# A change to a kernel

A Trainium2 kernel in raw Bass. Each change is traced through the code before it is run; then its result is given, and at the end why.

## The inputs

From the reference program:

~~~python
D_MODEL = 1024
BATCH = 1
SEQ = 512
DEPTH = 1
N_META = 16
CHUNK = 128
PAD_FRONT = CHUNK - N_META
D_MIX = D_MODEL
RET_HEADS = 4
RET_DK = D_MIX // 2 // RET_HEADS
RET_DV = D_MIX // 2 // RET_HEADS
MLSTM_HEADS = 4
MLSTM_DH = D_MIX // 2 // MLSTM_HEADS
CONV_K = 5
N_EXPERTS = 16
EC_CAPACITY = 2
D_FF = 128 * ((8 * D_MODEL // 3 + 127) // 128)
ROPE_BASE = 10000.0
EPS = 1e-6
NEG = -1e30
RET_QK = RET_HEADS * RET_DK
RET_V = RET_HEADS * RET_DV
ML_W = MLSTM_HEADS * MLSTM_DH
N_GATES = 4 * MLSTM_HEADS
PROJ_SIZES = (RET_QK, RET_QK, RET_V, RET_V, ML_W, ML_W, ML_W, ML_W, N_GATES)
PROJ_COLS = sum(PROJ_SIZES)
SPLIT_AT = tuple(int(s) for s in np.cumsum(PROJ_SIZES)[:-1])
N_MEM = 256
SSD_D_INNER = D_MODEL
SSD_HEAD_DIM = 64
SSD_HEADS = SSD_D_INNER // SSD_HEAD_DIM
SSD_GROUPS = 4
SSD_HEADS_PER_GROUP = SSD_HEADS // SSD_GROUPS
SSD_STATE = 128
SSD_CONV = 4
SSD_CHUNK = 128
SSD_CONV_DIM = SSD_D_INNER + 2 * SSD_GROUPS * SSD_STATE
DIL_HEADS_PER_GROUP = 4
def setup_inputs(seed=0):
    out = dict(first_inputs(seed))
    for name, value in second_inputs(seed + 1).items():
        if name != "x":
            out[name + "_2"] = value
    return out
def setup_inputs(seed=0):
    import zlib
    import numpy as np
    out = dict(_drawn_inputs(seed))
    spreads = {}
    factors = {'conv_b': 3.337,
     'dil_q_norm_w_2': 6.268,
     'dil_k_norm_w_2': 6.015,
     'mem_norm_w_2': 5.351,
     'mem_q_norm_w_2': 7.268,
     'mem_k_norm_w_2': 5.875,
     'ssd_conv_b_2': 8.0,
     'ssd_d_2': 8.0,
     'ssd_norm_w_2': 5.457,
     'norm_ffn_w_2': 3.942}
    for name, (base, spread) in spreads.items():
        noise = np.random.default_rng([zlib.crc32(name.encode()), seed]).standard_normal(out[name].shape)
        drawn = base * np.exp(spread * noise) if base else spread * noise
        out[name] = jnp.asarray(drawn.astype(out[name].dtype))
    for name, factor in factors.items():
        out[name] = (out[name] * factor).astype(out[name].dtype)
    return out
~~~

## The kernel

This version passes the check below. Parts that the changes do not touch are left out, as marked.

~~~python
from contextlib import ExitStack, contextmanager
import concourse.bass as bass
from concourse import mybir
ALU = mybir.AluOpType
ACT = mybir.ActivationFunctionType
F32 = mybir.dt.float32
I32 = mybir.dt.int32
U32 = mybir.dt.uint32
F32R = mybir.dt.float32r
AX_X = mybir.AxisListType.X
P = 128
D = 1024
KD = D // P
SEQ = 512
# ... lines 15 to 17 left out
EPS = 1e-6
NEG = -1e30
NT = SEQ // P
X_TILES = [(i, P, META + P * i) for i in range(NT)]
META_TILE = (NT, META, 0)
ALL_TILES = X_TILES + [META_TILE]
BY_POSITION = [META_TILE] + X_TILES
HEADS = 4
# ... lines 26 to 41 left out
class Stage:
# ... lines 43 to 49 left out
    def sb(self, name, shape, dt=F32, side="left"):
        return self.stack.enter_context(self.nc.sbuf_tensor(f"{self.name}_{name}", shape, dt, side=side,
                                                            align_bytes=MATMUL_ALIGN if dt == F32R else 32))
    def ps(self, name, shape, dt=F32):
        return self.stack.enter_context(self.nc.psum_tensor(f"{self.name}_{name}", shape, dt))
    def sem(self, name):
        return self.nc.alloc_semaphore(f"{self.name}_{name}")
# ... lines 57 to 61 left out
    before = nc.snapshot_sems()
    yield
    free_semaphores(nc, before)
class InOrder:
    def __init__(self, eng, sem):
        self.eng, self.sem, self.n = eng, sem, 0
    def issue(self, ins):
        self.n += 1
        ins.then_inc(self.sem, 1)
    def settle(self):
        self.eng.wait_ge(self.sem, self.n)
    def __call__(self, ins):
        self.issue(ins)
        self.settle()
def load(nc, name, pairs):
    with Stage(nc, name) as st:
        landed = st.sem("landed")
        with nc.Block() as block:
            @block.sync
            def _(sp):
                for dst, src in pairs:
                    sp.dma_start(dst, src).then_inc(landed, 16)
                sp.wait_ge(landed, 16 * len(pairs))
def normalise(nc, name, x, tiles, gain_col, ident, xT, gain_row=None, kept=None, feed=None, prime=False, loads=(), late_loads=(),
              ahead=None, tile_product=None, gain_in=None, tile_loads=None, side_loads=()):
# ... lines 87 to 89 left out
        ssq = st.sb("ssq", [P, n_tiles])
# ... lines 91 to 93 left out
        scaled = st.sb("scaled", [P, 2, D]) if kept is None else None
        gained = st.sb("gained", [P, 2, KD, P]) if split and kept is None else None
        turned = st.ps("turned", [P, 2, D])
        x_in = [st.sem(f"x_in{n}") for n in range(n_tiles if tile_loads else 0)]
        gain_done, high_done = st.sem("gain_done"), st.sem("high_done")
        cleared, squared, inverted, rooted = (st.sem(s) for s in ("cleared", "squared", "inverted", "rooted"))
        scale_done, turn_done, evac_done = st.sem("scale_done"), st.sem("turn_done"), st.sem("evac_done")
        dve_order, loaded, late_in, side_in = (st.sem(s) for s in ("dve_order", "loaded", "late_in", "side_in"))
        def turned_of(n):
            return turned[:, n % 2, :].rearrange("p (k c) -> p k c", k=KD)[:, :, 0:tiles[n][1]]
# ... lines 104 to 182 left out
                def apply_gain(n):
                    rows = tiles[n][1]
                    if n == 0 and side_loads:
                        dve.wait_ge(side_in, 16 * len(side_loads))
                    dve.wait_ge(turn_done, n + 1)
                    if n >= 2 and split:
                        dve.wait_ge(evac_done, n - 1)
                    gain = gain_col.unsqueeze(2).broadcast_to([P, KD, rows])
                    dve.tensor_tensor(to_split(n), turned_of(n), gain, ALU.mult).then_inc(gain_done, 1)
# ... lines 192 to 215 left out
                def _(pool):
                    feed.pool(pool)
# ... lines 218 to 268 left out
        self.col, self.rows, self.parts, self.tokens, self.after = col, rows, parts, tokens, after
# ... lines 270 to 273 left out
def added_chunks(w, source, x, tiles):
    return [(w[:, :, n * 256:(n + 1) * 256], source, token_jobs(
        tiles, 256, lambda nc, i, r, ps, n=n: nc.vector.tensor_tensor(
# ... lines 277 to 284 left out
def project(nc, name, chunks, wide=256, k_max=KD):
# ... lines 286 to 290 left out
    for _, job in jobs:
# ... lines 292 to 295 left out
        high = st.sb("high", [P, 2, k_max, wide], F32R)
        low = st.sb("low", [P, 2, k_max, wide], F32R)
# ... lines 298 to 312 left out
            def _(sp):
                for c, (w, _, _) in enumerate(chunks):
                    if c >= 2:
                        sp.wait_ge(low_done, c - 1)
                    sp.dma_start(slot_of(raw, c), w).then_inc(raw_in[c % 2], 16)
# ... lines 318 to 358 left out
            def _(act):
                def split(c):
                    act.wait_ge(raw_in[c % 2], 16 * (c // 2 + 1))
                    act.copy(slot_of(high, c), slot_of(raw, c)).then_inc(high_done, 1)
                split_and_take_out(act, "act", split)
            @block.vector
            def _(dve):
                def split(c):
                    dve.wait_ge(high_done, c + 1)
                    dve.tensor_tensor(slot_of(low, c), slot_of(raw, c), slot_of(high, c).bitcast(F32),
                                      ALU.subtract).then_inc(low_done, 1)
                split_and_take_out(dve, "dve", split)
SIDES = 3
class Feed:
    def __init__(self, nc, st, name, chunks, banks=3, wide=256, k_max=KD, pause=(), lead=0, side=(NT, 256),
                 dve_first=False, ring=None, primed=False, offset=0, kept=None):
        self.nc, self.chunks, self.banks, self.dve_first = nc, chunks, banks, dve_first
        self.jobs = [(c, job) for c, (_, _, js, *_) in enumerate(chunks) for job in js]
        self.first, self.last = {}, {}
        for n, (c, _) in enumerate(self.jobs):
# ... lines 379 to 382 left out
        for n, (_, job) in enumerate(self.jobs):
# ... lines 384 to 388 left out
        self.lag = banks - 1
# ... lines 390 to 392 left out
        self.n_chunks, self.ticks = len(chunks), self.when[-1] + banks + 3
        self.begin = self.end = 0
        self.at = {"pe": 0, "act": 0, "dve": 0, "pool": 0, "sp": 0}
# ... lines 396 to 402 left out
        self.raw, self.high, self.low = ring
# ... lines 404 to 428 left out
    def allot(self, ticks):
        assert all(a == self.end for a in self.at.values()), self.at
        self.begin, self.end = self.end, min(self.end + ticks, self.ticks)
    def allot_to(self, tick):
        self.allot(max(0, tick + self.lead - self.end))
    def run_to(self, tick, extra=None, first=None):
        self.run(max(0, tick + self.lead - self.end), extra, first=first)
# ... lines 436 to 438 left out
        self.at[engine] = max(self.at[engine], stop)
# ... lines 440 to 445 left out
        kp, nk, cols = self.chunks[c][0].shape
# ... lines 447 to 460 left out
    def sp(self, sp, r=0, rounds=1):
# ... lines 462 to 556 left out
    def dve(self, dve, r=0, rounds=1):
        for t in self.share("dve", r, rounds):
            self.take_out(dve, "dve", self.job_at.get(t - self.lag))
            self.follow(dve, "dve", t)
# ... lines 561 to 565 left out
    def pool(self, pool, r=0, rounds=1):
        for t in self.share("pool", r, rounds):
            for c in range(1 if self.primed else 0, self.splits()):
                if t == self.split_tick(c) and not (c == 0 and self.dve_first):
                    owner, at = self.chunk(c)
                    pool.wait_ge(owner.high_done, at + 1)
                    pool.tensor_tensor(owner.slot_of(owner.low, at), owner.slot_of(owner.raw, at),
                                       owner.slot_of(owner.high, at).bitcast(F32), ALU.subtract
                                       ).then_inc(owner.low_done, 1)
    def wait_for(self, engine, n):
        eng, count = self.place[n]
        engine.wait_ge(self.taken[eng], count)
    def run(self, ticks=None, extra=None, last=None, first=None):
# ... lines 579 to 581 left out
            def _(sp):
                if extra is not None:
                    extra(sp)
                self.sp(sp)
                if last is not None:
                    last(sp)
            @block.scalar
            def _(act):
                self.act(act)
            @block.vector
            def _(dve):
                if first is not None:
                    first(dve)
                self.dve(dve)
            @block.gpsimd
            def _(pool):
                self.pool(pool)
            @block.tensor
            def _(pe):
                self.pe(pe)
    def load(self, name, pairs, ticks, before=None):
        landed = self.nc.alloc_semaphore(name + "_landed")
# ... lines 604 to 611 left out
def split_of(st, name, shape, side="left"):
# ... lines 613 to 618 left out
            def _(act):
                for src, (high, _) in pairs:
                    act.copy(high, src).then_inc(high_done, 1)
            @block.vector
            def _(dve):
                for n, (src, (high, low)) in enumerate(pairs):
                    dve.wait_ge(high_done, n + 1)
                    dve.tensor_tensor(low, src, high.bitcast(F32), ALU.subtract).then_inc(low_done, 1)
                dve.wait_ge(low_done, len(pairs))
# ... lines 628 to 630 left out
    for n, (i, rows, _) in enumerate(tiles):
        order.issue(dve.bn_stats(stats[:rows, h * n_t + n, :], y[:rows, i, part]))
    order.settle()
    for n, (i, rows, _) in enumerate(tiles):
# ... lines 635 to 641 left out
    for n, (i, rows, _) in enumerate(tiles):
# ... lines 643 to 651 left out
    scale = float(P) ** -0.5
# ... lines 653 to 673 left out
        landed, trig_in, rot_half, rotated, abs_done, soft_done, arg_done = (
            st.sem(s) for s in ("landed", "trig_in", "rot_half", "rotated", "abs_done", "soft_done", "arg_done"))
        exp_done, decay_ready, scored, weighted_ready, mix_done, mix_out = (
            st.sem(s) for s in ("exp_done", "decay_ready", "scored", "weighted_ready", "mix_done", "mix_out"))
        var_ready, root_ready, dve_order, act_order = (
            st.sem(s) for s in ("var_ready", "root_ready", "dve_order", "act_order"))
# ... lines 680 to 694 left out
            def _(pool):
                feed.pool(pool)
# ... lines 697 to 829 left out
        turned = st.ps("turned", [P, len(ALL_TILES), 16])
        moved, abs_done, soft_done, rows_done, turn_done, copied, stored, dve_order, act_order = (
            st.sem(s) for s in ("moved", "abs_done", "soft_done", "rows_done", "turn_done", "copied", "stored",
                                "dve_order", "act_order"))
# ... lines 834 to 879 left out
            def _(pool):
                feed.pool(pool)
# ... lines 882 to 893 left out
            def _(sp):
                for g in range(4):
                    sp.dma_start(gates[:, g, :], gates16[g * HEADS:(g + 1) * HEADS, :]).then_inc(moved, 16)
                feed.sp(sp, 0, 2)
                sp.wait_ge(rows_done, 1)
                sp.dma_start(scratch, top[:, :, :]).then_inc(stored, 16)
                feed.sp(sp, 1, 2)
                sp.wait_ge(stored, 16)
def clear(nc, name, aps, value=0.0):
    with Stage(nc, name) as st:
        done = st.sem("done")
        with nc.Block() as block:
            @block.vector
            def _(dve):
                for ap in aps:
                    dve.memset(ap, value).then_inc(done, 1)
                dve.wait_ge(done, len(aps))
def mlstm(nc, io, qk, v1, mo, y, g_col, exp_col, max_dram, feed, mo_last):
    scale = float(P) ** -0.5
# ... lines 913 to 931 left out
        landed, scored, raw_ready, arg_ready, exp_ready, weight_ready, mix_done, mix_out = (
            st.sem(s) for s in ("landed", "scored", "raw_ready", "arg_ready", "exp_ready", "weight_ready",
                                "mix_done", "mix_out"))
        var_ready, root_ready, gn_in, dve_order = (
            st.sem(s) for s in ("var_ready", "root_ready", "gn_in", "dve_order"))
# ... lines 937 to 964 left out
            def _(pool):
                feed.pool(pool)
# ... lines 967 to 1118 left out
def turn_rows(nc, name, x, tiles, ident, xT, k_tiles=KD, feed=None):
    split = isinstance(xT, tuple)
    with Stage(nc, name) as st:
        turned = st.ps("turned", [P, 2, D])
        turn_done, high_done, taken = st.sem("turn_done"), st.sem("high_done"), st.sem("taken")
        def turned_of(n):
            return turned[:, n % 2, 0:k_tiles * P].rearrange("p (k c) -> p k c", k=k_tiles)[:, :, 0:tiles[n][1]]
# ... lines 1126 to 1141 left out
            def _(act):
                for n in range(len(tiles)):
                    if split:
                        act.wait_ge(turn_done, n + 1)
                        act.copy(part(xT[0], n), turned_of(n)).then_inc(high_done, 1)
                    if feed is not None:
                        feed.act(act, n, len(tiles))
# ... lines 1149 to 1162 left out
                def _(pool):
                    feed.pool(pool)
                @block.sync
                def _(sp):
                    feed.sp(sp)
# ... lines 1168 to 1179 left out
        turned = st.ps("turned", [P, 1024])
        taken = st.sem("taken")
        u_stored, h_stored, logits_done, shifted, exp_done, aff_done, turn_done, idx_done, slot_turned = (
            st.sem(s) for s in ("u_stored", "h_stored", "logits_done", "shifted", "exp_done", "aff_done",
                                "turn_done", "idx_done", "slot_turned"))
        dve_order = st.sem("dve_order")
# ... lines 1186 to 1198 left out
            def _(pool):
                for q in range(FF_AHEAD):
                    for half in range(2):
                        pool.wait_ge(ring.high_done, 2 * q + half + 1)
                        ring.make_low(pool, q, half).then_inc(ring.low_done, 1)
# ... lines 1204 to 1253 left out
            def _(act):
                act.wait_ge(shifted, 1)
                act.activation(logits[:, :, :], logits[:, :, :], ACT.Exp).then_inc(exp_done, 1)
                for q in range(FF_RING):
                    act.wait_ge(ring.raw_in[q], 16)
                    for half in range(2):
                        act.copy(ring.half_of(ring.high, q, half), ring.half_of(ring.raw, q, half)
                                 ).then_inc(ring.high_done, 1)
# ... lines 1262 to 1264 left out
FF_BLOCKS = [b for c in range(FF_N) for b in [("gate", c), ("up", c)] + ([("down", c - 2)] if c >= 2 else [])]
# ... lines 1266 to 1277 left out
        self.high = st.sb("expert_high", [P, FF_RING, KD * FF_CHUNK], F32R)
        self.raw_in = [st.sem(f"expert_raw_in{s}") for s in range(FF_RING)]
        self.low = [st.sb(f"expert_low{q}", [P, KD * FF_CHUNK], F32R) for q in range(FF_AHEAD)]
# ... lines 1281 to 1297 left out
    def load(self, sp, e, q):
        kind, c = FF_BLOCKS[q]
        first, width = FF_CHUNKS[c]
        src = self.tensors[kind][bass.ds(e, 1)].squeeze(0)[:, KD * first:KD * (first + width)]
        sp.dma_start(self.slot_of(self.raw, q)[:, 0:KD * width], src).then_inc(self.raw_in[q % FF_RING], 16)
# ... lines 1303 to 1312 left out
    at = {b: q for q, b in enumerate(FF_BLOCKS)}
    block_of, half_of, raw, high, low, raw_in, high_done, low_done = (
        ring.block_of, ring.half_of, ring.raw, ring.high, ring.low, ring.raw_in, ring.high_done, ring.low_done)
# ... lines 1316 to 1336 left out
        silu_done, hidden_done, turn_done, t_high_done, t_low_done, result_out, y_added, result_free = (
            st.sem(s) for s in ("silu_done", "hidden_done", "turn_done", "t_high_done", "t_low_done",
                                "result_out", "y_added", "result_free"))
# ... lines 1340 to 1364 left out
            def _(sp):
                def loads(e, first):
                    for q in range(first, FF_NB):
                        sp.wait_ge(low_done, (e * FF_NB + q) * 2 + 2)
                        ring.load(sp, e, q)
                loads(0, FF_RING + FF_AHEAD)
                with sp.Fori(1, EXPERTS) as e:
                    loads(e, 0)
# ... lines 1373 to 1428 left out
                    def turn(c):
                        s, width = c % 2, FF_CHUNKS[c][1]
                        slot = turn_slot(c)
                        pe.wait_ge(hidden_done, e * FF_N + c + 3)
                        pe.wait_ge(t_low_done, e * FF_N + c + (2 if c in (0, FF_N - 1) else 1))
                        for t in range(width // P):
                            last = pe.transpose(turn_p[:, slot, t * CAP:(t + 1) * CAP],
                                                hidden[:, s, t * P:(t + 1) * P], ident[:CAP, :CAP])
                        last.then_inc(turn_done, 1)
# ... lines 1438 to 1557 left out
def first_block(nc, io, h, h_dram, ident, dbg=None):
# ... lines 1559 to 1563 left out
    with Stage(nc, "b1") as st:
        cols = st.sb("cols", [P, COLS_1_N])
        h_pairs = [(h[:, 0:NT, :], io["x"][0].rearrange("(i p) d -> p i d", p=P)),
                   (h[0:META, NT, :], io["meta_tokens"])]
        def gain(name):
            a, n = COLS_1[name]
            return cols[:, a:a + n]
        gains = Stage(nc, "gains")
        gain_in = gains.sem("gain_in")
        with Stage(nc, "mix") as mx:
            normed = Stage(nc, "normed1")
# ... lines 1575 to 1721 left out
N_MEM = 256
# ... lines 1723 to 1726 left out
SSD_CONV = 4
XBC = D + 2 * SSD_GROUPS * P
XBC_TILES = XBC // P
DIL = ((128, 1), (512, 4), (2048, 16))
DIL_J = 4
DIL_HD = 64
DIL_HEADS = len(DIL) * DIL_J
DIL_W = DIL_HEADS * DIL_HD
MEM_HD = 192
MEM_W = HEADS * MEM_HD
# ... lines 1737 to 1744 left out
PEER_HEADS = 8
# ... lines 1746 to 1748 left out
SEQ_TILES = [(i, P, P * i) for i in range(NT)]
# ... lines 1750 to 1754 left out
def rms_groups(nc, name, xs, groups, width, gain, feed=None):
    n = len(xs)
    with Stage(nc, name) as st:
        squares = st.sb("squares", [P, 2, groups * width])
        ssq = st.sb("ssq", [P, n, groups])
        squared, summed, inverted, rooted, dve_order = (
            st.sem(s) for s in ("squared", "summed", "inverted", "rooted", "dve_order"))
        def grouped(ap):
            return ap.rearrange("p (g w) -> p g w", g=groups)
        with nc.Block() as block:
            @block.scalar
            def _(act):
                for i in range(n):
                    if i >= 2:
                        act.wait_ge(summed, i - 1)
                    act.activation(squares[:, i % 2, :], xs[i], ACT.Square).then_inc(squared, 1)
                if feed is not None:
                    feed.act(act, 0, 3)
                act.wait_ge(inverted, 1)
                act.activation(ssq[:, :, :], ssq[:, :, :], ACT.Sqrt).then_inc(rooted, 1)
# ... lines 1775 to 1777 left out
            def _(dve):
                order = InOrder(dve, dve_order)
                for i in range(n):
                    dve.wait_ge(squared, i + 1)
                    dve.tensor_reduce(ssq[:, i, :], grouped(squares[:, i % 2, :]), AX_X, ALU.add
                                      ).then_inc(summed, 1)
                dve.wait_ge(summed, n)
                order(dve.tensor_scalar(ssq[:, :, :], ssq[:, :, :], 1.0 / width, EPS, ALU.mult, ALU.add))
                dve.reciprocal(ssq[:, :, :], ssq[:, :, :]).then_inc(inverted, 1)
                if feed is not None:
                    feed.dve(dve, 0, 3)
                dve.wait_ge(rooted, 1)
                for i in range(n):
                    x = grouped(xs[i])
                    order(dve.tensor_tensor(x, x, ssq[:, i, :].unsqueeze(2).broadcast_to([P, groups, width]),
                                            ALU.mult))
                    own = gain[i] if isinstance(gain, list) else gain
                    g = (own.unsqueeze(1).broadcast_to([P, groups, width]) if own.shape[1] == width
                         else grouped(own))
                    order(dve.tensor_tensor(x, x, g, ALU.mult))
                if feed is not None:
                    feed.dve(dve, 2, 3)
            if feed is not None:
                @block.tensor
                def _(pe):
                    feed.pe(pe)
                @block.gpsimd
                def _(pool):
                    feed.pool(pool)
# ... lines 1807 to 1812 stand in the diff
        soft = st.sb("soft", [SSD_HEADS, SEQ])
        acum = st.sb("acum", [SSD_HEADS, SEQ])
        ones = st.sb("ones", [SSD_HEADS, SEQ])
        a = st.sb("a", [SSD_HEADS, 1])
        dt_col = st.sb("dt_col", [P, NT, SSD_HEADS])
        small = st.ps("small", [P, NT, 2, SSD_HEADS])
        turned = st.ps("turned", [P, 2, D])
        abs_done, soft_done, a_done, rows_done, cols_turned, x_turned, x_out, stored, dve_order, act_order = (
            st.sem(s) for s in ("abs_done", "soft_done", "a_done", "rows_done", "cols_turned", "x_turned", "x_out",
                                "stored", "dve_order", "act_order"))
        bias, a_log = COLS_2["dt_bias"][0], COLS_2["a_log"][0]
        with nc.Block() as block:
            @block.vector
            def _(dve):
                order = InOrder(dve, dve_order)
                order(dve.memset(ones[:, :], 1.0))
                order(dve.tensor_scalar(dt_raw[:, :], dt_raw[:, :], cols[:SSD_HEADS, bias:bias + 1], None, ALU.add))
# ... lines 1830 to 1832 left out
                order(dve.scalar_tensor_tensor(dt[:, :], dt_raw[:, :], 0.0, soft[:, :], ALU.max, ALU.add))
# ... lines 1834 to 1841 left out
                for i in range(NT):
                    dve.wait_ge(x_turned, i + 1)
                    order(dve.tensor_copy(xs[:, i, :], turned[:, i % 2, :]))
                    dve.sem_inc(x_out, 1)
# ... lines 1846 to 1851 left out
            def _(act):
                order = InOrder(act, act_order)
                act.activation(a[:, :], cols[:SSD_HEADS, a_log:a_log + 1], ACT.Exp).then_inc(a_done, 1)
                act.wait_ge(abs_done, 1)
                order(act.activation(soft[:, :], soft[:, :], ACT.Exp, scale=-1.0))
                act.activation(soft[:, :], soft[:, :], ACT.Ln, bias=1.0).then_inc(soft_done, 1)
                feed.act(act)
            @block.gpsimd
            def _(pool):
                feed.pool(pool)
# ... lines 1862 to 1884 left out
            def _(sp):
                feed.sp(sp, 0, 2)
                sp.wait_ge(rows_done, 1)
                sp.dma_start(scratch, acum[:, :]).then_inc(stored, 16)
                feed.sp(sp, 1, 2)
                sp.wait_ge(stored, 16)
def ssd(nc, io, xbc, acum_dram, acum_col, x_dt, z, y, feed, z_end):
    ring = 2 * SSD_RATIO
    with Stage(nc, "ssd") as st:
# ... lines 1894 to 1900 left out
        landed, scored, raw_ready, arg_ready, exp_ready, weight_ready, mix_done, mix_out, dve_order = (
            st.sem(s) for s in ("landed", "scored", "raw_ready", "arg_ready", "exp_ready", "weight_ready",
                                "mix_done", "mix_out", "dve_order"))
        rows_in = [st.sem("rows_in0"), st.sem("rows_in1")]
        with nc.Block() as block:
            @block.sync
            def _(sp):
# ... lines 1908 to 1914 left out
                sp.dma_start(keep[:, :, :], io["c_keep"]).then_inc(landed, 16)
                sp.dma_start(skip[:, :], io["ssd_d_row"].partition_broadcast(P)).then_inc(landed, 16)
# ... lines 1917 to 1921 left out
                sp.wait_ge(landed, 32)
            @block.gpsimd
            def _(pool):
                feed.pool(pool)
            @block.scalar
            def _(act):
                for p in range(SSD_HEADS):
                    g = p // SSD_RATIO
                    if p % SSD_RATIO == 0:
                        if p:
                            act.wait_ge(weight_ready, NT * p)
                        for n in range(NT):
                            act.wait_ge(scored, g * NT + n + 1)
                            act.copy(raw[:, n, n * P:], scores[:, (g * NT + n) % 2, n * P:]).then_inc(raw_ready, 1)
# ... lines 1936 to 1942 left out
            def _(dve):
                order = InOrder(dve, dve_order)
                dve.wait_ge(landed, 32)
                def exponents(p, n):
# ... lines 1947 to 1952 left out
                    dve.tensor_scalar(arg[:, m % 3, n * P:], xbc[:, p % ring, n * P:], acum_col[:, n, p:p + 1], 0.0,
                                      ALU.subtract, ALU.min).then_inc(arg_ready, 1)
# ... lines 1955 to 1961 left out
                def take_out(p):
                    part = slice(p * SSD_HD, (p + 1) * SSD_HD)
                    dve.wait_ge(mix_done, NT * (p + 1))
                    dve.scalar_tensor_tensor(y[:, :, part], y[:, :, part], skip[:, p:p + 1],
                                             mixed[:, p % 2, 0:NT * SSD_HD].rearrange("p (i e) -> p i e", i=NT),
                                             ALU.mult, ALU.add).then_inc(mix_out, 1)
# ... lines 1968 to 2012 left out
def rope(nc, io, qk, feed):
# ... lines 2014 to 2017 left out
    with Stage(nc, "rope") as st:
# ... lines 2019 to 2025 left out
        landed, reduced, sines, dve_order = (st.sem(s) for s in ("landed", "reduced", "sines", "dve_order"))
        with nc.Block() as block:
            @block.sync
            def _(sp):
                sp.dma_start(pos_i[:, :], io["positions"]).then_inc(landed, 16)
                sp.dma_start(inv[:, :], io["c_inv"].partition_broadcast(P)).then_inc(landed, 16)
                feed.sp(sp)
                sp.wait_ge(landed, 32)
# ... lines 2034 to 2065 left out
            def _(act):
                feed.act(act, 0, 4)
                act.wait_ge(reduced, 1)
                act.activation(rest[:, :, :, :], rest[:, :, :, :], ACT.Sin).then_inc(sines, 1)
                feed.act(act, 3, 4)
            @block.gpsimd
            def _(pool):
                feed.pool(pool)
            @block.tensor
            def _(pe):
                feed.pe(pe)
def attend(nc, name, units, ident, groups, wide, scale, s, pT, feed):
    n_u = len(units)
    rounds = n_u + 2
    with Stage(nc, name) as st:
# ... lines 2081 to 2083 left out
        turned = st.ps("turned", [P, 2, 512])
        mixed = st.ps("mixed", [P, 512])
        scored, masked, peaked, exped, turn_done, turn_out, mix_done, mix_out, dve_order = (
            st.sem(x) for x in ("scored", "masked", "peaked", "exped", "turn_done", "turn_out", "mix_done",
                                "mix_out", "dve_order"))
        with nc.Block() as block:
            @block.tensor
            def _(pe):
# ... lines 2092 to 2099 left out
                def turn(u):
# ... lines 2101 to 2174 left out
            def _(pool):
                feed.pool(pool)
            @block.sync
            def _(sp):
                feed.sp(sp)
# ... lines 2180 to 2206 left out
        dve_order = InOrder(nc.vector, st.sem("best_order"))
# ... lines 2208 to 2230 left out
        feed = Feed(nc, st, "proj_query", [(w_q[:, :, n * 256:(n + 1) * 256], hnT, [job(2 * n), job(2 * n + 1)])
                                           for n in range(PEER_HEADS)], banks=2, lead=1, dve_first=True)
# ... lines 2233 to 2238 left out
DENSE = NT - 1
# ... lines 2240 to 2250 left out
LATE = 2
ROW_RING = 7
# ... lines 2253 to 2402 left out
def peer_experts(nc, io, hn, hnT, h, ident, found, late, table, a_dram, g_dram, h_dram, out):
# ... lines 2404 to 2414 left out
    with Stage(nc, "peer") as st:
# ... lines 2416 to 2479 left out
        with nc.Block() as block:
# ... lines 2481 to 2571 left out
                def turn(i):
                    pe.wait_ge(select.finished, i + 2)
                    if i >= 1:
                        pe.wait_ge(turn_taken, i)
                    for w, src in enumerate((select.picked[:, 0, :, :].rearrange("p h t -> p (h t)"),
                                             select.picked[:, 1, :, :].rearrange("p h t -> p (h t)"),
                                             select.gates[:, (i + 1) % 2, :])):
                        pe.transpose(ps[:, 6, w * P:(w + 1) * P], src, ident[:, :]).then_inc(turn_done, 1)
# ... lines 2580 to 2705 left out
            def _(dve):
                accumulated = 0
                for q in range(PEER_BLOCKS):
# ... lines 2709 to 2724 left out
                    for task in plan[q]:
# ... lines 2726 to 2742 left out
                        elif kind == "dot":
# ... lines 2744 to 2746 left out
                            dve.scalar_tensor_tensor(row, row, 1.0, hn[:, DENSE, :], ALU.mult, ALU.mult,
                                                     accum_out=dots[:, n:n + 1]).then_inc(row_used, 1)
# ... lines 2749 to 2765 left out
def final_norms(nc, io, h_dram, x, others, ident, uT, feed):
    with Stage(nc, "fin") as st:
        gains = st.sb("gains", [P, 2, D])
        squares = st.sb("squares", [P, 2, D])
        scaled = st.sb("scaled", [P, 2, D])
        ssq = st.sb("ssq", [P, 2, NT])
        rstd = st.sb("rstd", [P, 2, NT])
        turned = st.ps("turned", [P, 2, D])
        x_in = [st.sem(f"x_in{i}") for i in range(NT)]
        gain_in = [st.sem(f"gain_in{w}") for w in range(2)]
        others_in, cleared, dve_order = (st.sem(s) for s in ("others_in", "cleared", "dve_order"))
        squared, inverted, rooted, scale_done = ([st.sem(f"{s}{w}") for w in range(2)] for s in (
            "squared", "inverted", "rooted", "scale_done"))
        turn_done, high_done, low_done = (st.sem(s) for s in ("turn_done", "high_done", "low_done"))
        def part(buf, i):
            return buf[:, :, i * P:(i + 1) * P]
        def turned_of(i):
            return turned[:, i % 2, :].rearrange("p (k c) -> p k c", k=KD)
        with nc.Block() as block:
# ... lines 2785 to 2818 left out
            def _(dve):
                order = InOrder(dve, dve_order)
                dve.memset(ssq[:, :, :], 1.0).then_inc(cleared, 1)
                for s in range(NT + 2):
                    for w, i in ((0, s), (1, s - 1)):
                        if 0 <= i < NT:
                            one = ssq[:, w, i:i + 1]
# ... lines 2826 to 2844 left out
            def _(pool):
                feed.pool(pool)
# ... lines 2847 to 2857 left out
def second_block(nc, io, x, h_dram, ident, out, dbg=None):
# ... lines 2859 to 2864 left out
    x_dram = nc.dram_tensor("scratch_x", [P, NT, D], F32).ap()
    qkv_dram = nc.dram_tensor("scratch_qkv", [NT, P, 3 * DIL_W], F32).ap()
    with Stage(nc, "b2") as st:
        cols = st.sb("cols", [P, COLS_2_N])
        def gain(name):
            a, n = COLS_2[name]
            return cols[:, a:a + n]
        with Stage(nc, "branches") as br:
            normed = Stage(nc, "normed")
# ... lines 2874 to 2918 left out
            def added(n, i, rows, col):
                cols = slice(n * 256, (n + 1) * 256)
                def emit(nc, ps):
                    nc.vector.wait_ge(x_back, 16)
# ... lines 2923 to 2929 left out
            mem_tiles = [(i, P, P * i) for i in range(N_MEM // P)]
            w_kv = io["w_mem_kv_2"][0].rearrange("(k p) c -> p k c", p=P)
            w_o = io["w_out_2"][0].rearrange("(k p) c -> p k c", p=P)
            dil_end = KD
            mkv_end = dil_end + 2 * (2 * MEM_W // 256)
# ... lines 2935 to 2944 left out
            with Stage(nc, "ssdbuf") as s1:
# ... lines 2946 to 2951 left out
                conv_done, silu_done, x_stored = s1.sem("conv_done"), s1.sem("silu_done"), s1.sem("x_stored")
                w0, b0 = COLS_2["conv_w"][0], COLS_2["conv_b"][0]
                def convolved(t):
                    def emit(nc, ps):
# ... lines 2956 to 2958 left out
                        done = SSD_CONV * t
                        for back in range(SSD_CONV):
# ... lines 2961 to 2965 left out
                            else:
                                nc.vector.wait_ge(conv_done, done + back - t)
# ... lines 2968 to 2992 left out
                def store_x(sp):
                    sp.dma_start(x_dram, x[:, 0:NT, :]).then_inc(x_stored, 16)
# ... lines 2995 to 3010 left out
                y_ssd = y
            mq = br.sb("mq", [P, NT, MEM_W])
            dilS = split_of(br, "dilS", [P, dil_k, SEQ])
            with Stage(nc, "dilbuf") as s1:
                qkv = s1.sb("qkv", [P, NT, 3 * DIL_W])
                y = x[:, NT, :].rearrange("p (i c) -> p i c", i=NT)
                q_gain = s1.sb("q_gain", [P, DIL_HD])
                k_gain = s1.sb("k_gain", [P, DIL_HD])
# ... lines 3019 to 3049 left out
                spare = [qkv[:, r, 0:2 * DIL_W].rearrange("p (g w) -> p g w", g=len(DIL)) for r in range(NT)]
                feed.allot(20)
                attend(nc, "dil", units, ident, len(DIL), SEQ, float(DIL_HD) ** -0.5, spare[0:2], spare[2:4], feed)
                feed.run()
                if dbg: dbg("y_dil", y[:, :, :])
                turn_rows(nc, "turn_dil", y, SEQ_TILES, ident, dilS, dil_k)
            free_semaphores(nc, branch_sems)
            normed.stack.close()
            with own_semaphores(nc), Stage(nc, "merge") as s1:
                ssd_side = Stage(nc, "ssdside")
                ssdS = split_of(ssd_side, "ssdS", [P, KD, SEQ], side="right")
                mkv = s1.sb("mkv", [P, N_MEM // P, 2 * MEM_W])
                merged = s1.sb("merged", [P, KD, SEQ])
                q_gain = s1.sb("q_gain", [P, MEM_HD])
                k_gain = s1.sb("k_gain", [P, MEM_HD])
                gated, merged_high, merged_low = (s1.sem(s) for s in ("gated", "merged_high", "merged_low"))
                x_back = s1.sem("x_back")
                mem_side = Stage(nc, "memside")
                mem = mem_side.sb("mem", [P, N_MEM // P, D], side="right")
# ... lines 3069 to 3095 stand in the diff
                        b = min(end, (a // P + 1) * P)
                        yield a // P, a % P, b - a
                        a = b
                y = mq
                units = [([[(mqT[a:a + n, t, i * P:(i + 1) * P], mkT[a:a + n, t, :]) for t, a, n in pieces_of(hd)]],
                          N_MEM, None,
                          (lambda g, n, hd=hd: mkv[:, n, MEM_W + hd * MEM_HD:MEM_W + (hd + 1) * MEM_HD]),
                          y[:, i, hd * MEM_HD:(hd + 1) * MEM_HD]) for i in range(NT) for hd in range(HEADS)]
                spare = [mkv[:, r % 2, r // 2 * N_MEM:(r // 2 + 1) * N_MEM].unsqueeze(1) for r in range(4)]
                feed.allot_to(ssd_end)
                attend(nc, "mem", units, ident, 1, N_MEM, float(MEM_HD) ** -0.5, spare[0:2], spare[2:4], feed)
                if dbg: dbg("y_mem", y[:, :, :])
                turn_rows(nc, "turn_mem", y, SEQ_TILES, ident, memS, mem_k)
                ssd_side.stack.close()
                out_side = Stage(nc, "outside")
                source["merged"] = split_of(out_side, "outS", [P, KD, SEQ], side="right")
# ... lines 3112 to 3114 left out
        with Stage(nc, "peerbuf") as s1:
            hn = s1.sb("hn", [P, NT, D])
            hnT = split_of(s1, "hnT", [P, KD, SEQ])
# ... lines 3118 to 3198 left out
def kernel(**inputs):
# ... lines 3200 to 3209 left out
    done = run_bass_kernel_spmd(nc, [arrays], core_ids=[0])
    return done.results[0]["result"]
~~~

## The check

Each version is built for the chip and then run in the instruction-level simulator with its race detector on. The run must end, and the outputs must be finite and agree with the reference within bounds. A version can fail by a data race, a semaphore race, a deadlock, NaN or inf, wrong values, a read of memory that it has not written, or a refusal by the build. The simulator fills memory that was never written with NaN and refuses most reads of bytes that still belong to an earlier tile.

## Change 1, to the kernel above

~~~diff
--- before.py
+++ after.py
@@ -1807,6 +1807,217 @@
                 @block.sync
                 def _(sp):
                     feed.sp(sp)
+def memory_path(nc, feed, ticks, ident, mem, mem_gain, mem_uT, mkv, mq, y_ssd, ssdS, mqT, mkT, q_gain, k_gain, loads, x_reload):
+    n_mem = N_MEM // P
+    first_mem, first_q, first_k = NT, NT + n_mem, 2 * NT + n_mem
+    wide = MEM_W // P
+    flat = mkv[:, :, :].rearrange("p a b -> p (a b)")
+    scaled = [flat[:, i * D:(i + 1) * D] for i in range(n_mem)]
+    gained = [flat[:, 2 * D:3 * D].rearrange("p (k c) -> p k c", k=KD),
+              flat[:, 0:D].rearrange("p (k c) -> p k c", k=KD)]
+    spare = [flat[:, 2 * D:3 * D], flat[:, D:2 * D]]
+    with Stage(nc, "mpath") as st:
+        mem_ssq = st.sb("mem_ssq", [P, n_mem])
+        mem_inv = st.sb("mem_inv", [P, n_mem])
+        mem_rstd = st.sb("mem_rstd", [P, n_mem])
+        q_ssq = st.sb("q_ssq", [P, NT, HEADS])
+        k_ssq = st.sb("k_ssq", [P, n_mem, HEADS])
+        turned = st.ps("turned", [P, 2, D])
+        mem_in, row_in = st.sem("mem_in"), st.sem("row_in")
+        turn_done, slot_free, ssd_high = st.sem("turn_done"), st.sem("slot_free"), st.sem("ssd_high")
+        cleared, mem_squared, mem_inverted, mem_rooted, mem_scaled, gain_done, mem_high, mem_low = (
+            st.sem("mem_" + x) for x in ("cleared", "squared", "inverted", "rooted", "scaled", "gain_done", "high", "low"))
+        q_squared, q_summed, q_inverted, q_rooted, q_normed = (
+            st.sem("q_" + x) for x in ("squared", "summed", "inverted", "rooted", "normed"))
+        k_squared, k_summed, k_inverted, k_rooted, k_normed = (
+            st.sem("k_" + x) for x in ("squared", "summed", "inverted", "rooted", "normed"))
+        dve_order = st.sem("dve_order")
+        def turned_of(m, k_tiles):
+            return turned[:, m % 2, 0:k_tiles * P].rearrange("p (k c) -> p k c", k=k_tiles)
+        def grouped(ap):
+            return ap.rearrange("p (g w) -> p g w", g=HEADS)
+        def cols(i):
+            return slice(i * P, (i + 1) * P)
+        with nc.Block() as block:
+            @block.sync
+            def _(sp):
+                for dst, at in loads[:1]:
+                    sp.dma_start(dst, at).then_inc(mem_in, 16)
+                for dst, at in loads[1:]:
+                    sp.dma_start(dst, at).then_inc(row_in, 16)
+                for t in range(7):
+                    feed.sp(sp, t, ticks)
+                sp.wait_ge(turn_done, NT)
+                dst, at, landed = x_reload
+                sp.dma_start(dst, at).then_inc(landed, 16)
+                feed.sp(sp, ticks - 1, ticks)
+            @block.gpsimd
+            def _(pool):
+                feed.pool(pool)
+            @block.tensor
+            def _(pe):
+                def turn(m, x, k_tiles):
+                    if m >= 2:
+                        pe.wait_ge(slot_free, m - 1)
+                    for k in range(k_tiles):
+                        last = pe.transpose(turned[:, m % 2, k * P:(k + 1) * P], x[:, k * P:(k + 1) * P], ident[:, :])
+                    last.then_inc(turn_done, 1)
+                feed.pe(pe, 0, ticks)
+                turn(0, y_ssd[:, 0, :], KD)
+                turn(1, y_ssd[:, 1, :], KD)
+                feed.pe(pe, 1, ticks)
+                turn(2, y_ssd[:, 2, :], KD)
+                turn(3, y_ssd[:, 3, :], KD)
+                feed.pe(pe, 2, ticks)
+                pe.wait_ge(mem_scaled, 1)
+                turn(first_mem, scaled[0], KD)
+                feed.pe(pe, 3, ticks)
+                pe.wait_ge(mem_scaled, 2)
+                turn(first_mem + 1, scaled[1], KD)
+                for t in range(4, 8):
+                    feed.pe(pe, t, ticks)
+                pe.wait_ge(mem_low, n_mem)
+                feed.pe(pe, 8, ticks)
+                for i in range(NT):
+                    pe.wait_ge(q_normed, i + 1)
+                    turn(first_q + i, mq[:, i, :], wide)
+                    feed.pe(pe, 9 + i, ticks)
+                for t in range(9 + NT, 18):
+                    feed.pe(pe, t, ticks)
+                for i in range(n_mem):
+                    pe.wait_ge(k_normed, i + 1)
+                    turn(first_k + i, mkv[:, i, 0:MEM_W], wide)
+                    feed.pe(pe, 18 + i, ticks)
+                feed.pe(pe, ticks - 1, ticks)
+            @block.scalar
+            def _(act):
+                def ssd_rows(i):
+                    act.wait_ge(turn_done, i + 1)
+                    act.copy(ssdS[0][:, :, cols(i)], turned_of(i, KD)).then_inc(ssd_high, 1)
+                def mem_scale(i):
+                    act.wait_ge(mem_inverted, i + 1)
+                    act.activation(mem_rstd[:, i:i + 1], mem_inv[:, i:i + 1], ACT.Sqrt).then_inc(mem_rooted, 1)
+                    act.wait_ge(mem_rooted, i + 1)
+                    act.wait_ge(mem_squared, n_mem)
+                    act.activation(scaled[i], mem[:, i, :], ACT.Copy, scale=mem_rstd[:, i:i + 1]
+                                   ).then_inc(mem_scaled, 1)
+                def mem_rows(i):
+                    act.wait_ge(gain_done, i + 1)
+                    act.copy(mem_uT[0][:, :, cols(i)], gained[i]).then_inc(mem_high, 1)
+                feed.act(act, 0, ticks)
+                ssd_rows(0)
+                ssd_rows(1)
+                feed.act(act, 1, ticks)
+                ssd_rows(2)
+                ssd_rows(3)
+                feed.act(act, 2, ticks)
+                act.wait_ge(mem_in, 16)
+                act.wait_ge(cleared, 1)
+                for i in range(n_mem):
+                    act.activation(spare[i], mem[:, i, :], ACT.Square, accum_out=mem_ssq[:, i:i + 1]
+                                   ).then_inc(mem_squared, 1)
+                mem_scale(0)
+                mem_scale(1)
+                feed.act(act, 3, ticks)
+                mem_rows(0)
+                mem_rows(1)
+                feed.act(act, 4, ticks)
+                act.wait_ge(mem_scaled, n_mem)
+                for i in range(NT):
+                    if i >= 2:
+                        act.wait_ge(q_summed, i - 1)
+                    act.activation(mem[:, i % 2, 0:MEM_W], mq[:, i, :], ACT.Square).then_inc(q_squared, 1)
+                feed.act(act, 5, ticks)
+                act.wait_ge(q_inverted, 1)
+                act.activation(q_ssq[:, :, :], q_ssq[:, :, :], ACT.Sqrt).then_inc(q_rooted, 1)
+                for t in range(6, 16):
+                    feed.act(act, t, ticks)
+                act.wait_ge(q_summed, NT)
+                for i in range(n_mem):
+                    act.activation(mem[:, i, 0:MEM_W], mkv[:, i, 0:MEM_W], ACT.Square).then_inc(k_squared, 1)
+                act.wait_ge(k_inverted, 1)
+                act.activation(k_ssq[:, :, :], k_ssq[:, :, :], ACT.Sqrt).then_inc(k_rooted, 1)
+                for t in range(16, ticks):
+                    feed.act(act, t, ticks)
+            @block.vector
+            def _(dve):
+                order = InOrder(dve, dve_order)
+                def ssd_rows(i):
+                    dve.wait_ge(ssd_high, i + 1)
+                    dve.tensor_tensor(ssdS[1][:, :, cols(i)], turned_of(i, KD), ssdS[0][:, :, cols(i)].bitcast(F32),
+                                      ALU.subtract).then_inc(slot_free, 1)
+                def mem_invert(i):
+                    one = mem_ssq[:, i:i + 1]
+                    dve.wait_ge(mem_squared, i + 1)
+                    order(dve.tensor_scalar(one, one, 1.0 / D, EPS, ALU.mult, ALU.add))
+                    dve.reciprocal(mem_inv[:, i:i + 1], one).then_inc(mem_inverted, 1)
+                def apply_gain(i):
+                    dve.wait_ge(turn_done, first_mem + i + 1)
+                    dve.tensor_tensor(gained[i], turned_of(first_mem + i, KD),
+                                      mem_gain.unsqueeze(2).broadcast_to([P, KD, P]), ALU.mult).then_inc(slot_free, 1)
+                    dve.sem_inc(gain_done, 1)
+                def mem_rows(i):
+                    dve.wait_ge(mem_high, i + 1)
+                    dve.tensor_tensor(mem_uT[1][:, :, cols(i)], gained[i], mem_uT[0][:, :, cols(i)].bitcast(F32),
+                                      ALU.subtract).then_inc(mem_low, 1)
+                def summed(ssq, squared, done, n):
+                    for i in range(n):
+                        dve.wait_ge(squared, i + 1)
+                        dve.tensor_reduce(ssq[:, i, :], grouped(mem[:, i % 2, 0:MEM_W]), AX_X, ALU.add
+                                          ).then_inc(done, 1)
+                def inverted(ssq, summed_sem, n, done):
+                    dve.wait_ge(summed_sem, n)
+                    order(dve.tensor_scalar(ssq[:, :, :], ssq[:, :, :], 1.0 / MEM_HD, EPS, ALU.mult, ALU.add))
+                    dve.reciprocal(ssq[:, :, :], ssq[:, :, :]).then_inc(done, 1)
+                def norm(x, root, gain, done):
+                    x = grouped(x)
+                    order(dve.tensor_tensor(x, x, root.unsqueeze(2).broadcast_to([P, HEADS, MEM_HD]), ALU.mult))
+                    dve.tensor_tensor(x, x, gain.unsqueeze(1).broadcast_to([P, HEADS, MEM_HD]), ALU.mult
+                                      ).then_inc(done, 1)
+                def take_turned(m, out):
+                    dve.wait_ge(turn_done, m + 1)
+                    dve.tensor_copy(out, turned_of(m, wide)).then_inc(slot_free, 1)
+                dve.memset(mem_ssq[:, :], 1.0).then_inc(cleared, 1)
+                feed.dve(dve, 0, ticks)
+                ssd_rows(0)
+                ssd_rows(1)
+                feed.dve(dve, 1, ticks)
+                ssd_rows(2)
+                ssd_rows(3)
+                feed.dve(dve, 2, ticks)
+                mem_invert(0)
+                mem_invert(1)
+                apply_gain(0)
+                feed.dve(dve, 3, ticks)
+                apply_gain(1)
+                mem_rows(0)
+                mem_rows(1)
+                feed.dve(dve, 4, ticks)
+                summed(q_ssq, q_squared, q_summed, NT)
+                feed.dve(dve, 5, ticks)
+                inverted(q_ssq, q_summed, NT, q_inverted)
+                dve.wait_ge(q_rooted, 1)
+                dve.wait_ge(row_in, 32)
+                for i in range(NT):
+                    norm(mq[:, i, :], q_ssq[:, i, :], q_gain, q_normed)
+                    feed.dve(dve, 6 + i, ticks)
+                for i in range(NT):
+                    take_turned(first_q + i, mqT[:, :, cols(i)])
+                    feed.dve(dve, 10 + i, ticks)
+                for t in range(10 + NT, 16):
+                    feed.dve(dve, t, ticks)
+                summed(k_ssq, k_squared, k_summed, n_mem)
+                inverted(k_ssq, k_summed, n_mem, k_inverted)
+                feed.dve(dve, 16, ticks)
+                dve.wait_ge(k_rooted, 1)
+                for i in range(n_mem):
+                    norm(mkv[:, i, 0:MEM_W], k_ssq[:, i, :], k_gain, k_normed)
+                feed.dve(dve, 17, ticks)
+                for i in range(n_mem):
+                    take_turned(first_k + i, mkT[:, :, cols(i)])
+                    feed.dve(dve, 18 + i, ticks)
+                for t in range(18 + n_mem, ticks):
+                    feed.dve(dve, t, ticks)
 def ssd_prepare(nc, io, cols, dt_raw, xbc, ident, acum_col, xs, x_dt, scratch, x_stored, feed):
     with Stage(nc, "ssp") as st:
         dt = st.sb("dt", [SSD_HEADS, SEQ])
@@ -3069,27 +3280,17 @@
                 mem_uT = split_of(mem_side, "mem_uT", [P, KD, N_MEM], side="right")
                 feed = merge_feed
                 feed.attach(s1)
-                feed.load("load_mem", [(mem[:, :, :], io["mem_2"][0].rearrange("(i p) d -> p i d", p=P)),
-                                       (q_gain[:, :], io["mem_q_row"].partition_broadcast(P)),
-                                       (k_gain[:, :], io["mem_k_row"].partition_broadcast(P))], 3)
-                feed.allot_to(dil_end)
-                normalise(nc, "norm_mem", mem, mem_tiles, gain("mem_g"), ident, mem_uT, feed=feed)
-                feed.allot(4)
-                turn_rows(nc, "turn_ssd", y_ssd, SEQ_TILES, ident, ssdS, feed=feed)
-                feed.allot(6)
-                rms_groups(nc, "norm_mq", [mq[:, i, :] for i in range(NT)], HEADS, MEM_HD, q_gain[:, :], feed)
                 mqT = s1.sb("mqT", [P, MEM_W // P, SEQ])
-                feed.allot(2)
-                turn_rows(nc, "turn_mq", mq, SEQ_TILES, ident, mqT, MEM_W // P, feed)
-                feed.run_to(mkv_end + feed.lag, lambda sp: sp.dma_start(x[:, 0:NT, :], x_dram).then_inc(x_back, 16))
+                mkT = s1.sb("mkT", [P, MEM_W // P, N_MEM])
+                feed.allot(22)
+                memory_path(nc, feed, 22, ident, mem, gain("mem_g"), mem_uT, mkv, mq, y_ssd, ssdS, mqT, mkT,
+                            q_gain[:, :], k_gain[:, :],
+                            [(mem[:, :, :], io["mem_2"][0].rearrange("(i p) d -> p i d", p=P)),
+                             (q_gain[:, :], io["mem_q_row"].partition_broadcast(P)),
+                             (k_gain[:, :], io["mem_k_row"].partition_broadcast(P))],
+                            (x[:, 0:NT, :], x_dram, x_back))
                 mem_side.stack.close()
-                feed.allot(2)
-                rms_groups(nc, "norm_mk", [mkv[:, i, 0:MEM_W] for i in range(N_MEM // P)], HEADS, MEM_HD,
-                           k_gain[:, :], feed)
-                mkT = s1.sb("mkT", [P, MEM_W // P, N_MEM])
                 memS = source["mem"] = split_of(s1, "memS", [P, mem_k, SEQ])
-                feed.allot(1)
-                turn_rows(nc, "turn_mk", mkv, mem_tiles, ident, mkT, MEM_W // P, feed)
                 def pieces_of(hd):
                     a, end = hd * MEM_HD, (hd + 1) * MEM_HD
                     while a < end:
~~~

### Trace

1. The hunks.
 - Hunk 1 adds `memory_path`: one Block for memory normalise, ssd turn, q norm and turn, k norm and turn. `scaled`, `gained` and `spare` are views of `mkv`. It adds PSUM `turned` [P,2,D] and semaphores `turn_done`, `slot_free`, `gain_done`, `mem_*`, `q_*`, `k_*`.
 - Hunk 2 removes `feed.load`, `normalise`, three `turn_rows`, two `rms_groups` and a `run_to`. It allocates `mkT` earlier, calls `feed.allot(22)` and hands the loads and the x reload to the new function.

2. Sizes and views. MEM_W = 4*192 = 768, so `mkv` is 2*1536 = 3072 floats a row and `flat` is 3D long. `scaled[0]` is 0:D and `scaled[1]` is D:2D. `gained[0]` is 2D:3D and `gained[1]` is 0:D. `spare[0]` is 2D:3D and `spare[1]` is D:2D. All fit. `turned` takes 8 KiB, four of eight banks, as in `turn_rows`, which also ran beside the feed.

3. Does the scratch collide? Squares go to both spares, then `mem_scale` waits `mem_squared` for 2 before `scaled[1]` overwrites `spare[1]`. `gained[0]` replaces `spare[0]` after DVE waited for `mem_squared` in `mem_invert`. `gained[1]` replaces `scaled[0]` after `dve.wait_ge(turn_done, first_mem + i + 1)`, which is 6 for i=1, so turn 4 has read it. Those lines order it.

4. Scalars. `mem_ssq` is cleared and ACT waits `cleared`. The reciprocal signals `mem_inverted`, the root signals `mem_rooted`, and ACT waits for `mem_rooted` even on its own result before using `mem_rstd`. Here the author treats same-engine read-after-write as needing a wait, which matches the Trainium skill's VectorE page: a same-engine read-after-write is not made safe by issue order.

5. PSUM slots. Turn m uses slot m%2 and waits `slot_free` >= m-1 for m>=2. Increments arrive in order: ssd 0 to 3 (count 4), gains 0 and 1 (6), q takes (10), k takes (12). Turn 2 needs 1, turn 6 needs 5, turn 11 needs 10. For ssd rows, DVE's low follows ACT's high through `ssd_high`, so both readers are done when the slot frees.

6. Handing `gained[i]` to ACT. DVE issues
 `dve.tensor_tensor(gained[i], turned_of(...), ..., ALU.mult).then_inc(slot_free, 1)` and next
 `dve.sem_inc(gain_done, 1)`.
 ACT does `act.wait_ge(gain_done, i + 1)` then `act.copy(mem_uT[0][:, :, cols(i)], gained[i])`. Does `gain_done` mean that the multiply finished? The completion increment is on `slot_free`. The increment of `gain_done` is a separate semaphore instruction with no wait between. The Trainium skill's PSUM page states that semaphore operations run on the sequencer, which waits only for earlier instructions to be dispatched, and that an increment attached to the producing instruction fires on its completion.

7. Contrast inside the kernel. `ssd_prepare` has `order(dve.tensor_copy(xs[:, i, :], ...))` and then `dve.sem_inc(x_out, 1)`. There `order` settles with `eng.wait_ge(self.sem, self.n)` before the bare increment. `apply_gain` has no settle. For i=0, DVE may raise `gain_done` to 1 while still writing 2D:3D. ACT then reads 2D:3D for `mem_rows(0)`.

8. Could another chain hold ACT back? Before `mem_rows(0)` ACT runs `feed.act(act, 3, ticks)`, whose body is left out. Its job waits concern feed matmuls. For i=0 DVE runs `feed.dve(dve, 3, ticks)` and `apply_gain(1)` after it, but ACT waits only for `gain_done` 1. For i=1 the increment is followed directly by `mem_rows(0)`, and ACT's `mem_rows(1)` waits only for 2. ACT waits nowhere printed for `slot_free`; the only waiter is PE's `turn`, and turn 6, needing 5, comes later and signals nothing to this copy. So the read of `gained[1]` is unordered with its write. DVE's own low reads it after `mem_high`, which inherits the same hole.

9. The k squares. K columns are three chunks of 256 over two tiles, six jobs from `dil_end` = 8: jobs 8 to 13. DVE's take-out is job t-lag, so with lag 2 and lead 0 (values left out) job 13 leaves at tick 15. ACT runs rounds 6 to 15, then
 `act.wait_ge(q_summed, NT)` and
 `act.activation(mem[:, i, 0:MEM_W], mkv[:, i, 0:MEM_W], ACT.Square)`.
 Who waits for the take-outs? `wait_for` waits `self.taken[eng]`, but the new function never calls it. The removed code had a Block boundary before `rms_groups`. Which engine takes each job is left out; a DVE take-out would be unordered with ACT's read, and an ACT one would be a same-engine read without a wait. This is a second opening of the same kind.

10. The q path. ACT squares into `mem[:, i % 2, ...]`, waiting `q_summed` i-1 from i=2; `mem_scaled` for 2 precedes the overwrite. DVE waits `q_rooted` and `row_in` 32, two DMAs of 16. `norm` settles the first multiply and attaches `q_normed` to the second, so PE's transpose of `mq` is ordered.

11. Can it deadlock? PE turn 8 needs `slot_free` 7, the first q take, which DVE reaches after four norms and rounds 6 to 9. PE has done ticks 9 and 10 by then. With three banks tick 11 needs job 8 out, which the engine that takes it does in its round 10. Round 16 on ACT follows `k_inverted`, which DVE raises before its round 16. No cycle appears.

12. SP skips rounds 7 to 20 and calls round 21. `rms_groups` likewise calls rounds 0 and 2 of 3, so `share` catches up. The x reload waits `turn_done` 4, after all reads of `y_ssd`. `mkT` adds 6*256*4 = 6 KiB beside `mem_side`; the total cannot be formed.

13. Weighing. The gain handoff in steps 6 to 8 needs no hidden value: a bare `sem_inc` stands in for completion, and ACT reads SBUF bytes DVE may still be writing. It comes before the k squares, which are a second likely race. Both are unordered accesses to one buffer, so the forecast is that the race detector reports a data race, first on `gained`.

Verdict before the run: it fails with a data race (chance of passing: 9 in 100).

### Result

The version failed with a data race.

~~~text
RaceCondition: Single-core race (core 0)
READ(merge_mkv) without proper synchronization with prior op WRITE(merge_mkv) which is DVE instruction #1882, but this READ is only synchronized with DVE instructions through #1881.
Prior Instruction I-14068 : DVE TensorTensor wait:S[mpath_turn_done]>=5 out=[dt.float32@merge_mkv_set+2048:[[3072, 128], [1, 1024]]] in=[dt.float32@mpath_turned_set:[[2048, 128], [1, 1024]], dt.float32@b2_cols_set+8:[[98, 128], [1, 8], [0, 128]]] op=AluOpType.mult  update:S[mpath_slot_free]++1
Current Instruction I-13977 : ACT TensorCopy wait:S[mpath_mem_gain_done]>=1 out=[dt.float32r@memside_mem_uT_high_set:[[2048, 128], [256, 8], [1, 128]]] in=[dt.float32@merge_mkv_set+2048:[[3072, 128], [1, 1024]]]  update:S[mpath_mem_high]++1
~~~

## Trying a fix

Steps 6 to 8 found this: ACT I-13977 reads `gained[0]` (`merge_mkv+2048`) after `gain_done` 1, while DVE #1882 completes only on `slot_free`. DVE must wait for `slot_free` before that `sem_inc`. Step 9's hole is likely too: ACT squares K without waiting for jobs 8 to 13.

~~~diff
--- before.py
+++ after.py
@@ -1934,4 +1934,6 @@
                     feed.act(act, t, ticks)
                 act.wait_ge(q_summed, NT)
+                for n in range(KD, KD + n_mem * wide // 2):
+                    feed.wait_for(act, n)
                 for i in range(n_mem):
                     act.activation(mem[:, i, 0:MEM_W], mkv[:, i, 0:MEM_W], ACT.Square).then_inc(k_squared, 1)
@@ -1956,4 +1958,5 @@
                     dve.tensor_tensor(gained[i], turned_of(first_mem + i, KD),
                                       mem_gain.unsqueeze(2).broadcast_to([P, KD, P]), ALU.mult).then_inc(slot_free, 1)
+                    dve.wait_ge(slot_free, first_mem + i + 1)
                     dve.sem_inc(gain_done, 1)
                 def mem_rows(i):
~~~

Four ssd releases precede the gains, so `slot_free` reaches 5 and 6 exactly when each multiply completes; only then does `gain_done` rise. The `wait_for` calls hold the K squares until jobs 8 to 13 have left, likely at tick 15, which both engines have reached. The risk is that the left-out `place` or `lead` differs, which would deadlock or leave a race, or that another hidden fault shows. Passing is more likely. Chance of passing: 77 in 100.

The patched version passed the check.

The run confirms that the patched version passes; it was not run on a chip. The edit in `apply_gain`, the second hunk, cures the gain handoff; with it DVE issues nothing behind each multiply until the multiply completes. "DVE must wait" is too strong: ACT could wait for `slot_free` 5 and 6 instead. The `wait_for` calls rest on left-out job numbers, engines and ticks. No run tested the `apply_gain` edit without those calls, so their need is not proven.

## Why change 1 failed

The rule is on the Trainium skill's PSUM page: a semaphore operation on the sequencer waits for earlier instructions to be dispatched, not completed, so a bare increment behind the producer, with no wait or drain between, does not signal its completion, while one attached to the producer does. Before the change these lines were protected by `normalise`, which attaches `gain_done` to the multiply itself. By the same page a chip could be harmed too: ACT could read stale bytes (not run).

The trace in hindsight. The forecast before the first run was right: the data race was on `gained`. Steps 6 to 8 decided it and hold.

Recounts hold: `mkv` rows of 3072 floats, turn 6 needing `slot_free` 5, turn 11 needing 10, and K jobs 8 to 13 if the left-out lines number them as step 9 does.

Step 9's second fault is likely real but was not run alone. The patched version waits for those six jobs on ACT. It also completes with the same round order and the larger allocation, which supports steps 11 and 12 for the simulator; step 11's three banks and step 12's `share` still rest on left-out lines.

To carry over. When a new cross-engine handoff is signalled by a bare `sem_inc`, check that the producer is settled first or that the consumer waits on the semaphore attached to the producing instruction.
